# A change to a kernel

A Trainium2 kernel in raw Bass. Each change is traced through the code before it is run; then its result is given, and at the end why.

## The inputs

From the reference program:

~~~python
D_MODEL = 1024
BATCH = 1
SEQ = 256
DEPTH = 1
ML_HEADS = 4
ML_DQK = 128
ML_DV = 128
ML_W = ML_HEADS * ML_DQK
ML_CHUNK = 64
ML_CONV = 4
NSA_QH = 8
NSA_KVH = 2
NSA_DH = 64
NSA_GROUP = NSA_QH // NSA_KVH
NSA_W = NSA_QH * NSA_DH
NSA_KV_W = NSA_KVH * NSA_DH
CMP_BLOCK = 32
CMP_STRIDE = 16
CMP_HIDDEN = 256
SEL_BLOCK = 64
SEL_TOPN = 8
SEL_FORCE_BONUS = 1e4
WINDOW = 512
Q_BLOCK = 128
MEM_LEN = 256
MEM_HEADS = 4
MEM_DH = 128
MEM_W = MEM_HEADS * MEM_DH
N_EXPERTS = 32
TOP_K = 4
D_FF = D_MODEL
SWIGLU_ALPHA = 1.702
SWIGLU_LIMIT = 7.0
MOE_BLOCK = 256
N_BRANCH = 3
ROPE_THETA = 10000.0
EPS = 1e-6
NEG = -1e30
IN_SPLITS = (ML_W, ML_W, ML_HEADS * ML_DV, ML_HEADS * ML_DV, ML_HEADS, ML_HEADS,
             NSA_W, NSA_KV_W, NSA_KV_W, NSA_KV_W, NSA_KV_W, NSA_KV_W, NSA_KV_W, NSA_QH * 3,
             MEM_W, N_BRANCH * D_MODEL)
D_IN = sum(IN_SPLITS)
kernel_name = "hybrid_mlstm_nsa_memxattn_moe_block"
~~~

The reference program's inputs, by name, type and shape:

~~~text
x: float32 [1, 256, 1024]
mem: float32 [1, 256, 1024]
g_mix: float32 [1, 1024]
w_in: float32 [1, 1024, 6944]
ml_conv_w: float32 [1, 4, 1024]
ml_conv_b: float32 [1, 1024]
ml_b_i: float32 [1, 4]
ml_b_f: float32 [1, 4]
ml_g_out: float32 [1, 4, 128]
nsa_g_q: float32 [1, 64]
nsa_g_k: float32 [1, 3, 64]
cmp_pos_k: float32 [1, 32, 64]
cmp_w1_k: float32 [1, 32, 64, 256]
cmp_b1_k: float32 [1, 256]
cmp_w2_k: float32 [1, 256, 64]
cmp_pos_v: float32 [1, 32, 64]
cmp_w1_v: float32 [1, 32, 64, 256]
cmp_b1_v: float32 [1, 256]
cmp_w2_v: float32 [1, 256, 64]
g_mem: float32 [1, 1024]
w_mem_kv: float32 [1, 1024, 1024]
mem_g_q: float32 [1, 128]
mem_g_k: float32 [1, 128]
w_br_ml: float32 [1, 512, 1024]
w_br_nsa: float32 [1, 512, 1024]
w_br_mem: float32 [1, 512, 1024]
w_out: float32 [1, 1024, 1024]
g_ffn: float32 [1, 1024]
w_router: float32 [1, 1024, 32]
b_router: float32 [1, 32]
w_gu: float32 [1, 32, 1024, 2048]
b_gu: float32 [1, 32, 2048]
w_down: float32 [1, 32, 1024, 1024]
b_down: float32 [1, 32, 1024]
~~~

## The kernel

This version passes the check below. Parts that the changes do not touch are left out, as marked.

~~~python
from contextlib import ExitStack
import numpy as np
import concourse.bass as bass
from concourse import mybir
F32 = mybir.dt.float32
I32 = mybir.dt.int32
ALU = mybir.AluOpType
ACT = mybir.ActivationFunctionType
AX = mybir.AxisListType
P = 128
D = 1024
SEQ = 256
NT = SEQ // P
KT = D // P
NH_ML, DH_ML = 4, 128
QH, KVH, DH = 8, 2, 64
# ... lines 17 to 21 left out
NE, TOPK = 32, 4
SLOT_TOK = 32
ITEMS = NE + SEQ * TOPK // SLOT_TOK
PAIRS = ITEMS // 2
# ... lines 26 to 28 left out
AT_ORDER, AT_PACK, AT_LAST = NE, 2 * NE, 2 * NE + PAIRS
# ... lines 30 to 32 left out
UNSEL = -4096.0
# ... lines 34 to 36 left out
NSLOT = 6
SLOT = 4096
NSLOTS = 12
# ... lines 40 to 44 left out
SLOT_OF = {name: n % NSLOT for n, (name, _) in enumerate(CHUNKS)}
CHUNK_NO = {name: n for n, (name, _) in enumerate(CHUNKS)}
TRUNK_TURNS = [sum(slot == n for slot in SLOT_OF.values()) for n in range(NSLOT)]
FILLER = {0: [("pl00", -1), ("pl01", -1)], 1: [("pl10", -1)], 2: [("pl11", -1), ("bgn00", 0)], 3: [("bgn00", 1)],
          4: [("bgn01", 0), ("bgn01", 1)], 5: [("bgn10", 0)], 6: [("bgn10", 1), ("bgn11", 0)], 7: [("bgn11", 1)]}
# ... lines 50 to 57 stand in the diff
             "bgm10", "ST3", "MB3", "num2", "bgm11", "num3"]
# ... lines 59 to 74 left out
X1 = ["xT00", "xT10", "wo11", "xT01", "xT11"]
TAIL = ["lT", "lg", "count", "rank", "first", "rT", "it", "itw"]
BANK, TURN = {}, {}
for n, name in enumerate(JOBS + X1 + TAIL):
    if n < len(JOBS):
        BANK[name] = n % NB
# ... lines 81 to 88 stand in the diff
def const_table():
    parts, at = {}, 0
    cols = []
    def add(name, a):
        nonlocal at
        full = np.zeros((P, a.shape[1]), np.float32)
        full[:a.shape[0]] = a
        parts[name] = (at, a.shape[1])
        at += a.shape[1]
        cols.append(full)
    p = np.arange(P)
    add("iota", np.tile(np.arange(ITEMS, dtype=np.float32), (P, 1)))
    add("full", np.tile(np.arange(SLOT_TOK, SEQ, SLOT_TOK, dtype=np.float32), (P, 1)))
    add("pcol", p[:, None].astype(np.float32))
    n = np.arange(NE)
    key = (NE - 1 - n + np.where(n == 0, 1 << 20, 0) + np.where(n == 1, 1 << 19, 0)).astype(np.float32)
    add("key", np.tile(key, (P, 1)))
    add("seat", np.tile(np.array(SEATS, np.float32), (P, 1)))
# ... lines 107 to 120 stand in the diff
    def rope(pos):
# ... lines 122 to 126 left out
        add(f"sin{i}", s)
# ... lines 128 to 135 stand in the diff
    add("ones", np.ones((P, P), np.float32))
    return np.concatenate(cols, 1), parts
CONST, CPART = const_table()
FIRST = CPART["mhalf"][0], CPART["slots"][0]
LATE = CPART["mask256"][0]
KEPT = CPART["ident"][0] - LATE
VROWS = 92
# ... lines 143 to 145 left out
def hybrid_layer(nc, A, const, out):
    with ExitStack() as ctx:
        def sb(name, *shape, dt=F32):
            return ctx.enter_context(nc.sbuf_tensor(name, list(shape), dt))
        sems = {}
        def S(name):
# ... lines 152 to 160 stand in the diff
        pieces += [(None, spare), ("cst", CONST.shape[1] - LATE), ("gcol", KT)]
        mem = sb("mem", P, sum(n for _, n in pieces))
        where, a = {}, 0
        for name, n in pieces:
# ... lines 165 to 171 stand in the diff
        slot = [mem[:, a:a + SLOT] for a in slots_at]
        uT = where["uT"].rearrange("p (k t) -> p k t", k=KT)
        x_sb = where["x_sb"].rearrange("p (i d) -> p i d", i=NT)
        nkv = where["nkv"].rearrange("p (i n) -> p i n", i=NT)
# ... lines 176 to 182 stand in the diff
        rank_it = sb("rank_it", P, NT, ITEMS + 2)
        w_it = sb("w_it", P, NT, ITEMS)
        idx = sb("idx", 1, AT_LAST + 1, dt=I32)
        banks = [ctx.enter_context(nc.psum_tensor(f"bank{i}", [P, 512], F32)) for i in range(NB)]
        bank_full = [S(f"bank_full{i}") for i in range(NB)]
        bank_free = [S(f"bank_free{i}") for i in range(NB)]
        w_full = [S(f"w_full{i}") for i in range(NSLOTS)]
        def C(name):
            a, n = CPART[name]
            return late[:, a:a + n] if a < LATE else cst[:, a - LATE:a - LATE + n]
        def bank(job):
            return banks[BANK[job]]
        def arrived(eng, job):
            eng.wait_ge(bank_full[BANK[job]], TURN[job] + 1)
        def read(ins, job):
            return ins.then_inc(bank_free[BANK[job]], 1)
        def was_read(eng, job):
            eng.wait_ge(bank_free[BANK[job]], TURN[job] + 1)
        def mid(ap, n):
            return ap.unsqueeze(1).to_broadcast([ap.shape[0], n, ap.shape[1]])
        def last(ap, n):
            return ap.unsqueeze(2).to_broadcast([ap.shape[0], ap.shape[1], n])
        ident = C("ident")
        ones = C("ones")
        memn = sc[:, :].rearrange("p (i d) -> p i d", i=NT)
        un = cp[:, 0:2048].rearrange("p (i d) -> p i d", i=NT)
        memT = mT[:, :].rearrange("p (k t) -> p k t", k=KT)
        mergedT = mT[:, :].rearrange("p (k t) -> p k t", k=KT)
# ... lines 211 to 216 stand in the diff
        blk = vo[:, 1024:2048].rearrange("p (b m n) -> p b m n", b=2, m=16)
# ... lines 218 to 248 left out
        num = sp_[:, 1152:2184].rearrange("p (h i e) -> p h i e", h=4, i=NT)
        hml = sp_[:, 2184:3208].rearrange("p (i h e) -> p i h e", i=NT, h=4)
        Sn = [sp_[:, 800 * b:800 * b + 798] for b in range(2)]
# ... lines 252 to 258 stand in the diff
        xgT, xg_next = [sp_[:, 384 + 512 * n:896 + 512 * n].rearrange("p (c n) -> p c n", c=KT) for n in range(2)]
# ... lines 260 to 263 left out
        brow = [mq[:, 1024 + 512 * row:1536 + 512 * row] for row in range(2)]
        brow_in = (S("brow_even"), S("brow_odd"))
        lg = route[:, 0:64].rearrange("p (i e) -> p i e", i=NT)
# ... lines 267 to 276 left out
        seat = route[0:32, 284:285]
        Eit = sp_[0:32, 128:128 + ITEMS]
# ... lines 279 to 281 left out
        Hs = route[0:32, 488:488 + NE]
        AA = route[0:32, 520:521 + 2 * NE]
        pairs = route[0:32, 936:937]
        half, whole = route[0:32, 932:933], route[0:32, 934:935]
# ... lines 286 to 289 left out
        first, end = ends[:, 0:1], ends[:, 1:2]
        before = route[0:1, 752:752 + NE]
        nlast = route[0:1, 786:787]
        packs = route[0:1, 792:792 + ITEMS].rearrange("p (j g) -> p j g", g=2)
        packed = route[0:1, 856:856 + PAIRS]
        squares = sp_[:, 1152:2176]
        lTs = sp_[:, 640:640 + SEQ]
        ACC = [[banks[2 * i + h] for h in range(2)] for i in range(NT)]
        BG, BX, BH = banks[4], banks[5], [banks[6], banks[7]]
# ... lines 299 to 303 left out
        def slot_no(q, odd):
            return q if not odd else NSLOT + q if q < 4 else 6 + q
        def load_chunk(sp, e, q, odd):
            if q < 4:
                n, src = 2, w_gu[e].rearrange("(p c) n -> p c n", p=P)[:, 2 * q:2 * q + 2, :]
            else:
                n, src = 4, w_dn[e].rearrange("(p r) n -> p r n", p=P)[:, 4 * (q - 4):4 * (q - 4) + 4, :]
            n_slot = slot_no(q, odd)
            sp.dma_start(slot[n_slot].rearrange("p (c n) -> p c n", c=n), src).then_inc(w_full[n_slot], 16)
# ... lines 313 to 325 left out
        def _(sp):
# ... lines 327 to 345 left out
            def everywhere(dst, a):
                sp.dma_start(dst, a.partition_broadcast(P)).then_inc(S("bc_in"), 16)
            for n, (name, _) in enumerate(CHUNKS):
# ... lines 349 to 368 left out
                if n == 1:
                    for args in vec_rows:
                        load_rows(sp, *args)
                    sp.dma_start(cst[:, 0:FIRST[0] - LATE], const[:, LATE:FIRST[0]]).then_inc(S("cst_in"), 16)
                    sp.dma_start(cst[:, FIRST[1] - LATE:], const[:, FIRST[1]:]).then_inc(S("cst_in"), 16)
                    sp.dma_start(gcol, A["g_ffn"][0].rearrange("(p c) -> p c", c=KT)).then_inc(S("gcol_in"), 16)
                    everywhere(g_mk, A["mem_g_k"][0])
                    everywhere(g_mq, A["mem_g_q"][0])
# ... lines 377 to 383 stand in the diff
                    sp.dma_start(bif[:, 0:1], A["ml_b_i"].rearrange("a h -> h a")).then_inc(S("small_in"), 16)
                    sp.dma_start(bif[:, 1:2], A["ml_b_f"].rearrange("a h -> h a")).then_inc(S("small_in"), 16)
            sp.dma_start(wr, A["w_router"][0].rearrange("(c p) n -> p c n", p=P)).then_inc(S("wr_in"), 16)
            arrived(sp, "hv")
            load_chunk(sp, 1, 0, True)
            for q in (5, 0, 1):
                arrived(sp, ("bgn01", "bgn11", None, None, None, "pl11")[q])
# ... lines 391 to 401 stand in the diff
            load_chunk(sp, 1, 2, True)
            for q in (3, 4):
# ... lines 404 to 415 stand in the diff
                for q in range(4):
                    sp.wait_ge(S("gu_done"), f * 4 + (q + 1))
                    load_chunk(sp, ahead, q, not odd)
                    if q == 2:
                        sp.wait_ge(S("brow_used"), f + 1)
                        sp.dma_start(strips(brow[not odd]),
                                     b_gu[bass.ds(ahead, 1), :].rearrange("o (s n) -> (o s) n", s=4)).then_inc(brow_in[not odd], 16)
                for q in (4, 5):
                    sp.wait_ge(S("down_done"), f * 2 + (q - 3))
                    if q == 5 and final:
                        for h, sem in ((0, w_full[SLOT_ODD_LAST]), (1, S("last_half"))):
                            o = SLOT // 2 * h
                            src = w_dn[ahead].rearrange("(p r) n -> p (r n)", p=P)[:, SLOT + o:SLOT + o + SLOT // 2]
# ... lines 429 to 435 stand in the diff
            load_round(NE - 3, True)
            load_round(NE - 2, False, final=True)
            for i in range(NT):
                sp.wait_ge(S("left_out"), i + 1)
                sp.dma_start(out_t[:, i, 0:512], x2[:, i, 0:512]).then_inc(S("out_done"), 16)
            sp.wait_ge(S("out_done"), 16 * 2 * NT)
# ... lines 442 to 451 stand in the diff
            for c in range(16, 32, 4):
                power(st[:, c:c + 4])
            arrived(pool, "mv1")
            pool.dma_start(w2[:, 0], A["cmp_w2_k"][0].rearrange("(f p) d -> p f d", p=P)).then_inc(S("w2_in"), 16)
# ... lines 456 to 467 stand in the diff
            def begin(job):
                assert JOBS[at[0]] == job, (job, JOBS[at[0]])
                at[0] += 1
                if TURN[job] >= 1:
                    pe.wait_ge(bank_free[BANK[job]], TURN[job])
# ... lines 473 to 484 left out
            def tiles(a):
                return [a[:, k, :] for k in range(KT)]
            def natural(jobs, w, n, src=tiles(uT), kt=KT, c0=0):
                for i, job in jobs:
                    b = begin(job)
                    for k in range(kt):
                        mm = nc.tensor.matmul(b[:, 0:n], src[k][:, P * i:P * i + P], w[:, k, c0:c0 + n],
                                              start=k == 0, stop=k == kt - 1)
                    done(mm, job)
            def slot3(name, kt, n):
                return chunk(name)[:, 0:kt * n].rearrange("p (k n) -> p k n", k=kt)
# ... lines 496 to 517 left out
            mk_part(0, 1)
# ... lines 519 to 524 stand in the diff
            for i in range(NT):
                pe.wait_ge(S("x_norm"), i + 1)
# ... lines 527 to 533 stand in the diff
# ... lines 534 to 558 left out
                mm = nc.tensor.matmul(b[0:4, 256 * j:256 * j + 256], C("sum4")[:, 4 * j:4 * j + 4], gws, start=True, stop=True)
# ... lines 560 to 599 left out
                mm = nc.tensor.matmul(b[:, 24 * i:24 * i + 24], gws[:, P * i:P * i + P], C("sum4")[:, 8:32], start=True, stop=True)
# ... lines 601 to 670 left out
                    mm = nc.tensor.matmul(b[:, 32 * f:32 * f + 32], hidp[:, n, P * f:P * f + P], C("sum4"), start=True, stop=True)
# ... lines 672 to 814 left out
            for k in range(KT):
# ... lines 816 to 830 stand in the diff
# ... lines 831 to 834 left out
            def warm(b, n, a=cst[:, KEPT:KEPT + 320]):
                for _ in range(n):
                    nc.tensor.matmul(b[:, 0:a.shape[1]], ident, a, start=True, stop=True, skip_group_check=True)
# ... lines 838 to 844 stand in the diff
# ... lines 845 to 854 left out
            nc.tensor.matmul(b[:, 0:NE], C("strict"), sel[:, 0, :], start=True, stop=True)
# ... lines 856 to 874 stand in the diff
            for i in range(NT):
# ... lines 876 to 889 stand in the diff
                    mm = nc.tensor.matmul(b[:, ITEMS * i:ITEMS * i + ITEMS], wTs[0:NE, P * i:P * i + P], Eit,
# ... lines 891 to 909 stand in the diff
# ... lines 910 to 912 left out
                mm.then_inc(S("scattered"), 1)
# ... lines 914 to 930 left out
            def right_scatter(pairs):
# ... lines 932 to 934 left out
                for t in range(NT):
                    for hh, r in ((0, slice(64, P)), (1, slice(0, 64))):
# ... lines 937 to 965 stand in the diff
                    mm = nc.tensor.transpose(BX[:, 256 + P * t:256 + P * t + P], Gw[:, t].rearrange("p g n -> p (g n)"), ident)
# ... lines 967 to 976 left out
            def both_down(e, odd):
                for d in range(2):
                    down(d, e, odd)
            def either(seat_no, work):
                with pe.If((seat_no & 1) > 0):
                    work(1)
                with pe.Else():
                    work(0)
            def pair(j, first=False):
# ... lines 986 to 998 left out
                if not first:
                    pe.wait_ge(S("x_live"), j * 2 + 1)
                    two_up(left, 0)
                    pe.wait_ge(S("act_turned"), i)
                    pe.wait_ge(S("y_evac"), i - 1)
                    either(before, lambda odd: down(0, before, odd))
                pe.wait_ge(S("x_live"), j * 2 + 2)
                third_up(left, 0)
# ... lines 1007 to 1037 stand in the diff
            pe.wait_ge(S("y_evac"), last_pair * 2 + 1)
            pe.wait_ge(S("st_evac"), last_pair + 1)
            left_scatter()
            pe.wait_ge(S("act_turned"), last_pair * 2 + 2)
# ... lines 1042 to 1045 left out
        def _(act):
# ... lines 1047 to 1238 left out
            nc.scalar.activation(rTs, bank("rT")[0:NE, 0:256], ACT.Copy).then_inc(S("ranks_turned"), 1)
            copy("rT", wTs, bank("rT")[:, 256:512])
# ... lines 1241 to 1247 stand in the diff
                    ins = nc.scalar.activation(y_sb[64 * n:64 * n + 64, 512:1024], BG[64:P, :], ACT.Copy)
                ins.then_inc(S("y_evac"), 1)
            def weights(j):
                act.wait_ge(S("st_full"), j + 1)
                nc.scalar.activation(STs, BX[:, 256:512], ACT.Copy).then_inc(S("st_evac"), 1)
            def pair(j, first=False):
# ... lines 1254 to 1260 stand in the diff
            last_pair = act.value_load(idx[0:1, AT_LAST:], min_val=NE // 2 - 1, max_val=PAIRS - 1)
# ... lines 1262 to 1273 left out
        def _(dve):
            V = nc.vector
            counts = {}
            def step(ins, name="dve"):
                counts[name] = counts.get(name, 0) + 1
                ins.then_inc(S(name), 1)
                dve.wait_ge(S(name), counts[name])
            def step_read(ins, job):
                read(ins, job)
                was_read(dve, job)
            def rstd(dst, src, n):
                step(V.tensor_scalar(dst, src, 1.0 / n, EPS, ALU.mult, ALU.add), "mean_ready")
                dve.wait_ge(S("rstd_done"), counts["mean_ready"])
# ... lines 1287 to 1307 left out
            arrived(dve, "vec2T")
# ... lines 1309 to 1315 stand in the diff
            step(V.memset(pre[:, :, 0:3], 0.0), "pad_zero")
            def head_norm(x, ss, g, hd, sq, nh):
                step(V.tensor_reduce(ss, sq, AX.X, ALU.add))
                rstd(ss, ss, hd)
                step(V.tensor_tensor(x, x, last(ss, hd), ALU.mult))
                return V.tensor_tensor(x, x, mid(g, nh), ALU.mult)
# ... lines 1322 to 1328 left out
            for n in range(2):
                for j in range(4 * n, 4 * n + 4):
# ... lines 1331 to 1333 left out
                    for a in range(1, CONV):
                        col = vcol[:, 16 + 8 * a + j:17 + 8 * a + j]
                        ins = V.scalar_tensor_tensor(out=qk[:, j, :], in0=pre[:, j, a:a + SEQ], scalar=col, in1=qk[:, j, :],
# ... lines 1337 to 1414 left out
# ... lines 1415 to 1433 stand in the diff
            step(V.tensor_tensor(h2, h2, osig, ALU.mult), "hml_ready")
# ... lines 1435 to 1456 left out
            kn = ksq[0:30, 128:192].unsqueeze(1)
# ... lines 1458 to 1464 stand in the diff
                    job = f"{name}{n // 2}{n % 2}"
# ... lines 1466 to 1533 left out
            for h in range(2):
                if h == 1:
                    x1_part(1, 1)
# ... lines 1537 to 1548 stand in the diff
# ... lines 1549 to 1561 left out
            for i in range(NT):
                ins = V.scalar_tensor_tensor(out=cum[:, i, :], in0=cum[:, i, :], scalar=float(TOPK), in1=eqv[:, i, :],
# ... lines 1564 to 1569 left out
# ... lines 1570 to 1576 stand in the diff
            V.tensor_scalar(over, cb[0:NE, 0:NE], cb[0:NE, 32:33], None, ALU.is_gt)
            step_read(V.tensor_scalar(cntc, C("full")[0:NE, :], cb[0:NE, 33:34], None, ALU.is_lt), "count")
# ... lines 1579 to 1582 left out
            step(V.scalar_tensor_tensor(out=over, in0=n32, scalar=place, in1=C("seat")[0:NE, :], op0=ALU.is_equal, op1=ALU.mult))
# ... lines 1584 to 1586 left out
            rk = rank_it[:, :, 0:NE]
            arrived(dve, "rank")
# ... lines 1589 to 1595 stand in the diff
# ... lines 1596 to 1604 left out
# ... lines 1605 to 1614 stand in the diff
                return table[:, :, bass.ds(j * 2, 2)].unsqueeze(3).to_broadcast([P, NT, 2, n])
            def slots(n):
# ... lines 1617 to 1619 left out
            def weighted(j):
                V.tensor_tensor(Gw, slots(64), of_pair(rank_it, j, 64), ALU.is_equal).then_inc(S("Gw_made"), 1)
# ... lines 1622 to 1624 left out
# ... lines 1625 to 1638 stand in the diff
# ... lines 1639 to 1651 left out
            def pair(j, first=False, final=False):
# ... lines 1653 to 1660 left out
                if not final:
                    dve.wait_ge(S("g_evac"), j + 1)
# ... lines 1663 to 1674 stand in the diff
# ... lines 1675 to 1691 left out
    arrays, A = {}, {}
# ... lines 1693 to 1695 left out
        A[name] = nc.dram_tensor(f"in_{name}", a.shape, mybir.dt.from_np(a.dtype), kind="ExternalInput").ap()
# ... lines 1697 to 1702 left out
~~~

## The check

Each version is built for the chip and then run in the instruction-level simulator with its race detector on. The run must end, and the outputs must be finite and agree with the reference within bounds. A version can fail by a data race, a semaphore race, a deadlock, NaN or inf, wrong values, a read of memory that it has not written, or a refusal by the build. The simulator fills memory that was never written with NaN and refuses most reads of bytes that still belong to an earlier tile. The race detector takes semaphore waits and drains, with what follows from them, as order. Queue order serves between TensorE's matmuls and transposes, except in the row-tile case below; on another engine it does not order a compute instruction's write after an earlier compute instruction's read, whatever the distance. It also counts as data races, when nothing orders them, two engines on one PSUM bank and 32-partition quadrant, reads included; two matmuls from different row tiles of one tiling mode into one bank and quadrant; and two Pool instructions in which different Q7 cores both read or both write the same 16 partitions, the cores being counted from each operand's start partition. A wait on an engine's compute instruction covers its earlier compute instructions. Most reads of SBUF or PSUM bytes last written under another tensor's name are refused, padding included.

## Change 1, to the kernel above

~~~diff
--- before.py
+++ after.py
@@ -50,8 +50,8 @@
 def job_order():
     four = [f"{a}{b}" for a in range(2) for b in range(2)]
     jobs = ["vecT", "memT00", "memT01", "mk0", "mk1", "memT10", "memT11"]
-    jobs += ["vec2T"] + [f"uT{x}" for x in four]
-    jobs += ["mv0", "mv1", "mq0", "mq1", "qk0", "qk1", "qk2", "qk3"]
+    jobs += ["mv0", "vec2T"] + [f"uT{x}" for x in four]
+    jobs += ["mv1", "mq0", "mq1", "qk0", "qk1", "qk2", "qk3"]
     jobs += ["mkT0", "mkT1", "v0", "v1", "gw", "mqT0", "mqT1", "gif", "ms0", "ms1", "o0", "o1", "gT"]
     jobs += ["mP0", "mP1", "ms2", "ms3", "nq0", "mo0", "mP2", "mP3", "nq1", "mo1", "ngate"]
     jobs += ["ST0", "MB0", "bgm00", "ST1", "MB1", "num0", "bgm01", "ST2", "MB2", "num1",
@@ -81,8 +81,8 @@
     elif name == "wo11":
         BANK[name] = 0
     else:
-        at = [x for x in X1 + TAIL if x != "wo11"].index(name)
-        BANK[name] = 4 + (at + 1) % 4
+        BANK[name] = {"xT00": 5, "xT10": 6, "xT01": 7, "xT11": 4, "lT": 5, "lg": 6, "count": 7, "rank": 4,
+                      "first": 5, "rT": 7, "it": 5, "itw": 4}[name]
     TURN[name] = sum(BANK[other] == BANK[name] for other in list(BANK)[:-1])
 JOBS += X1 + TAIL
 assert len(BANK) == len(JOBS)
@@ -107,14 +107,18 @@
     later = [m > PAD_AT for m in range(NE + 1)]
     add("later", np.tile(np.array(later[:NE] + later[1:], np.float32), (P, 1)))
     add("pack", np.tile(np.float32(NE) ** np.arange(2, dtype=np.float32), (P, 1)))
+    add("strict", (p[:, None] < p[None, :]).astype(np.float32))
+    add("sum32", np.tile(np.eye(32, dtype=np.float32), (4, 1)))
+    add("scale", np.full((P, NE), float(NE), np.float32))
+    add("nhalf", np.full((P, 1), -0.5, np.float32))
     causal = np.where(p[None, :] > p[:, None], np.float32(NEG), np.float32(0)).astype(np.float32)
     add("mask256", np.concatenate([np.zeros((P, P), np.float32), causal], 1))
     add("upper", (p[:, None] <= p[None, :]).astype(np.float32))
-    add("strict", (p[:, None] < p[None, :]).astype(np.float32))
     ends = np.arange(NCMP) * CMP_STRIDE + CMP_BLOCK - 1
     ok = np.stack([ends[None, :] <= (p + P * i)[:, None] for i in range(NT)], 1)
     add("cmp01", ok.astype(np.float32).reshape(P, -1))
     add("cmpadd", np.where(ok, np.float32(0), np.float32(NEG)).astype(np.float32).reshape(P, -1))
+    add("sum4", np.tile(np.eye(32, dtype=np.float32), (4, 1)))
     half = DH // 2
     inv = np.power(10000.0, (-np.arange(half, dtype=np.float32) / np.float32(half)).astype(np.float64))
     inv = inv.astype(np.float32)
@@ -128,8 +132,6 @@
     c, s = rope(np.tile(ends, KVH))
     add("cosc", c)
     add("sinc", s)
-    add("sum4", np.tile(np.eye(32, dtype=np.float32), (4, 1)))
-    add("scale", np.full((P, NE), float(NE), np.float32))
     add("mhalf", np.full((P, 8), -0.5, np.float32))
     add("ident", np.eye(P, dtype=np.float32))
     add("slots", np.tile(np.arange(SLOT_TOK, dtype=np.float32), (P, 2)))
@@ -152,9 +154,9 @@
             if name not in sems:
                 sems[name] = ctx.enter_context(nc.semaphore(name))
             return sems[name]
-        pieces = [("sp_", 3712), (None, 512), ("x_sb", 2048), ("ring", NSLOT * SLOT), ("qk", 2048), ("vo", 2056),
-                  ("cp", 8 * (SEQ + 3)), ("nqr", 1024), ("nkv", NT * 512), ("bg1", 2048), ("bg0", 2048), ("mT", 2048),
-                  ("uT", 2048), ("kcv", 158), ("vcol", 8 + VROWS), ("bcg", 288), ("st", 176),
+        pieces = [("sp_", 3712), (None, 512), ("uT", 2048), ("ring", NSLOT * SLOT), ("qk", 2048), ("vo", 2056),
+                  ("cp", 8 * (SEQ + 3)), ("nqr", 1024), ("nkv", NT * 512), ("bg1", 2048), ("bg0", 2048), ("x_sb", 2048), ("mT", 2048),
+                  ("kcv", 158), ("vcol", 8 + VROWS), ("bcg", 256),
                   ("gsb", NT * 24), ("bif", 2), ("wr", KT * NE)]
         spare = SLOT_LAST + SLOT - sum(n for _, n in pieces) - KEPT
         assert spare >= 0
@@ -165,7 +167,8 @@
             where[name] = mem[:, a:a + n]
             a += n
         sp_, qk, vo, mT, cp, nqr, bg0, bg1 = [where[x] for x in ("sp_", "qk", "vo", "mT", "cp", "nqr", "bg0", "bg1")]
-        kcv, vcol, bcg, st, cst, gcol = [where[x] for x in ("kcv", "vcol", "bcg", "st", "cst", "gcol")]
+        kcv, vcol, bcg, cst, gcol = [where[x] for x in ("kcv", "vcol", "bcg", "cst", "gcol")]
+        st = sb("st", P, 160)
         qk = qk.rearrange("p (j t) -> p j t", j=8)
         ring = where["ring"].rearrange("p (s n) -> p s n", n=SLOT)
         slots_at = [LOOP_SP + SLOT * (n + 1) for n in range(10)] + [LOOP_SP, SLOT_LAST]
@@ -176,7 +179,7 @@
         gsb = where["gsb"].rearrange("p (i n) -> p i n", i=NT)
         wr = where["wr"].rearrange("p (k n) -> p k n", k=KT)
         bif = where["bif"][0:4, :]
-        late = sp_[:, 896:896 + LATE]
+        late = sp_[:, 192:192 + LATE]
         route = sp_[:, 1232:2176]
         sc = sb("sc", P, 2048)
         mq = sb("mq", P, 2048)
@@ -211,6 +214,7 @@
         mkv = sc[:, :].rearrange("p (i d) -> p i d", i=NT)
         pre = cp[:, :].rearrange("p (j t) -> p j t", j=8)
         x2 = sc[:, :].rearrange("p (i d) -> p i d", i=NT)
+        x1T = sc[:, :].rearrange("p (k t) -> p k t", k=KT)
         vaug = vo[:, 0:NT * 4 * 129].rearrange("p (i h e) -> p i h e", i=NT, h=4)
         osig = vo[:, 1032:2056].rearrange("p (i n) -> p i n", i=NT)
         k2 = vo[:, 0:1024].rearrange("p (b h t) -> p b h t", b=2, h=2)
@@ -252,7 +256,8 @@
         PTn = [sp_[:, 1600 + 1024 * b:2624 + 1024 * b] for b in range(2)]
         g_q, g_k = bcg[:, 0:64], bcg[:, 64:256]
         g_ml, g_mq, g_mk = bg1[:, 1280:1792], bg1[:, 1792:1920], bg1[:, 1920:2048]
-        b_r = bcg[:, 256:288]
+        b_r = sp_[:, 192 + LATE:192 + LATE + NE]
+        assert 192 + LATE + NE <= 640
         r_f, r_B, r_g, r_M, r_nm = (rows[:, 256 * n:256 * n + 256] for n in range(5))
         Gm = sp_[:, 0:128].rearrange("p (i g n) -> p i g n", i=NT, g=2)
         STs = sp_[:, 128:384]
@@ -377,7 +382,6 @@
                     everywhere(g_q, A["nsa_g_q"][0])
                     everywhere(g_k, A["nsa_g_k"][0].rearrange("b d -> (b d)"))
                     everywhere(g_ml, A["ml_g_out"][0].rearrange("b d -> (b d)"))
-                    everywhere(b_r, A["b_router"][0])
                 if n == 5:
                     sp.dma_start(wgw[:, :, 0:8], w_in[:, C_IF:C_IF + 8].rearrange("(c p) n -> p c n", p=P)).then_inc(S("small_in"), 16)
                     sp.dma_start(wgw[:, :, 8:32], w_in[:, C_NG:C_NG + 24].rearrange("(c p) n -> p c n", p=P)).then_inc(S("small_in"), 16)
@@ -391,11 +395,13 @@
                 load_chunk(sp, 0, q, False)
             arrived(sp, "nv3")
             load_chunk(sp, 1, 1, True)
+            load_chunk(sp, 1, 4, True)
             arrived(sp, "pn11")
             load_chunk(sp, 0, 2, False)
             for e in range(2):
                 sp.dma_start(strips(brow[e]), b_gu[e:e + 1, :].rearrange("o (s n) -> (o s) n", s=4)).then_inc(brow_in[e], 16)
             sp.dma_start(late, const[:, 0:LATE]).then_inc(S("late_in"), 16)
+            sp.dma_start(b_r, A["b_router"][0].partition_broadcast(P)).then_inc(S("late_in"), 16)
             for g in range(4):
                 sp.dma_start(b_dn[32 * g:32 * g + 32, :], A["b_down"][0][:, 512 * (g % 2):512 * (g % 2) + 512]).then_inc(S("bdn_in"), 16)
             sp.wait_ge(S("merged"), 8)
@@ -404,12 +410,10 @@
                 arrived(sp, f"wo{q - 3}1")
                 load_chunk(sp, 0, q, False)
             arrived(sp, "lT")
-            load_chunk(sp, 1, 3, True)
+            load_chunk(sp, 1, 5, True)
             arrived(sp, "rank")
             sp.wait_ge(S("x2_ready"), 2)
-            load_chunk(sp, 1, 4, True)
-            sp.wait_ge(S("wts_ready"), 1)
-            load_chunk(sp, 1, 5, True)
+            load_chunk(sp, 1, 3, True)
             def load_round(n, odd, final=False):
                 f = sp.value_load(idx[0:1, bass.ds(n, 1)], min_val=0, max_val=ITEMS - 1)
                 ahead = sp.value_load(idx[0:1, bass.ds(n + (AT_ORDER + 1), 1)], min_val=0, max_val=NE - 1)
@@ -429,7 +433,7 @@
                             sp.dma_start(slot[SLOT_ODD_LAST][:, o:o + SLOT // 2], src).then_inc(sem, 16)
                     else:
                         load_chunk(sp, ahead, q, not odd)
-            sp.wait_ge(S("idx_ready"), 1)
+            sp.wait_ge(S("order_ready"), 1)
             with sp.Fori(0, NE // 2 - 2) as r:
                 load_round(r * 2 + 1, True)
                 load_round(r * 2 + 2, False)
@@ -442,10 +446,10 @@
         @block.gpsimd
         def _(pool):
             powers = [0]
-            def power(ap):
+            def power(ap, half="mhalf"):
                 powers[0] += 1
                 pool.wait_ge(S("mean_ready"), powers[0])
-                nc.gpsimd.tensor_tensor(ap, ap, C("mhalf")[0:ap.shape[0], 0:ap.shape[1]], ALU.pow).then_inc(S("rstd_done"), 1)
+                nc.gpsimd.tensor_tensor(ap, ap, C(half)[0:ap.shape[0], 0:ap.shape[1]], ALU.pow).then_inc(S("rstd_done"), 1)
             pool.wait_ge(S("first_in"), 16)
             for c in range(8, 12):
                 power(st[:, c:c + 1])
@@ -456,12 +460,13 @@
             pool.dma_start(w2[:, 1], A["cmp_w2_v"][0].rearrange("(f p) d -> p f d", p=P)).then_inc(S("w2_in"), 16)
             for c in (128, 136):
                 power(st[:, c:c + 8])
-            power(st[:, 168:176])
+            power(st[:, 111:119])
             for c in range(144, 152, 2):
                 power(st[:, c:c + 2])
-            power(st[0:30, 152:153])
+            power(st[0:30, 119:120])
+            pool.wait_ge(S("late_in"), 32)
             for c in (12, 13):
-                power(st[:, c:c + 1])
+                power(st[:, c:c + 1], "nhalf")
         @block.tensor
         def _(pe):
             at = [0]
@@ -519,6 +524,7 @@
             for n in range(1, 4):
                 for i in range(NT):
                     mk_part(n, i)
+            natural([(0, "mv0")], slot3("mv", KT, 512), 512, src=tiles(memT))
             pe.wait_ge(S("vec_in"), 16 * len(vec_rows))
             b = begin("vec2T")
             done(nc.tensor.transpose(b[:, 0:VROWS], vec, ident[0:VROWS, 0:VROWS]), "vec2T")
@@ -527,7 +533,7 @@
                 for h in range(2):
                     transposes(f"uT{i}{h}", [(P * k, un[:, i, P * (4 * h + k):P * (4 * h + k) + P]) for k in range(4)])
             pe.wait_ge(S("cst_in"), 32)
-            natural([(i, f"mv{i}") for i in range(NT)], slot3("mv", KT, 512), 512, src=tiles(memT))
+            natural([(1, "mv1")], slot3("mv", KT, 512), 512, src=tiles(memT))
             for x in ("00", "01", "10", "11"):
                 was_read(pe, f"uT{x}")
             natural([(i, f"mq{i}") for i in range(NT)], slot3("mq", KT, 512), 512)
@@ -816,15 +822,44 @@
                 g = k % 4
                 for i in range(NT):
                     was_read(pe, f"xT{i}{k // 4}")
-                mm = nc.tensor.matmul(b[32 * g:32 * g + 32, 0:SEQ], wr[:, k, :], uT[:, k, :], start=k < 4, stop=k >= 4)
+                mm = nc.tensor.matmul(b[32 * g:32 * g + 32, 0:SEQ], wr[:, k, :], x1T[:, k, :], start=k < 4, stop=k >= 4)
             done(mm, "lT")
             was_read(pe, "lT")
+            pe.wait_ge(S("late_in"), 32)
             b = begin("lg")
             for i in range(NT):
-                mm = nc.tensor.matmul(b[:, NE * i:NE * i + NE], lTs[:, P * i:P * i + P], C("sum4"), start=True, stop=True)
+                mm = nc.tensor.matmul(b[:, NE * i:NE * i + NE], lTs[:, P * i:P * i + P], C("sum32"), start=True, stop=True)
             done(mm, "lg")
             for name in ("pn00", "pn01", "pn10", "pn11", "wo00", "wo01", "wo10", "wo11"):
                 was_read(pe, name)
+            def gather_part(b, c, o, g):
+                n = g.shape[2]
+                for t in range(NT):
+                    mm = nc.tensor.matmul(b[:, o:o + n], x2[:, t, P * c:P * c + P], g[:, t], start=t == 0, stop=t == NT - 1)
+                return mm
+            def bias(n, row):
+                for s in range(4):
+                    p = 32 * s
+                    mm = nc.tensor.matmul(BH[n][p:p + 32, :], ones[p:p + 1, 0:32], brow[row][p:p + 1, :],
+                                          start=False, stop=False, skip_group_check=True)
+                mm.then_inc(S("brow_used"), 1)
+            def trunk_turns(n_slot):
+                return TRUNK_TURNS[n_slot] if n_slot < NSLOT else 0
+            def landed(q, e, odd):
+                n_slot = slot_no(q, odd)
+                pe.wait_ge(w_full[n_slot], e * 8 + (8 if odd else 16 * (trunk_turns(n_slot) + 1)))
+                return slot[n_slot]
+            def up(q, e, n, odd):
+                w = landed(q, e, odd).rearrange("p (c n) -> p c n", c=2)
+                for c in range(2):
+                    k = 2 * q + c
+                    if k == 5:
+                        pe.wait_ge(brow_in[odd], e * 8 + (8 if odd else 16))
+                    for s in range(4):
+                        mm = nc.tensor.matmul(BH[n][32 * s:32 * s + 32, :], xgT[:, k, 32 * n:32 * n + 32],
+                                              w[:, c, 512 * s:512 * s + 512], start=k == 0, stop=k == KT - 1,
+                                              skip_group_check=True)
+                mm.then_inc(S("gu_done"), 1)
             def keep_x1(i, hh):
                 nc.tensor.matmul(ACC[i][hh][:, :], ident, x_sb[:, i, 512 * hh:512 * hh + 512],
                                  start=True, stop=False, skip_group_check=True)
@@ -838,7 +873,6 @@
             for i in range(NT):
                 for hh in range(2):
                     keep_x1(i, hh)
-            pe.wait_ge(S("late_in"), 16)
             pe.wait_ge(S("sel_ready"), 1)
             b = begin("count")
             key, scale = C("key")[0:1, :], C("scale")
@@ -856,19 +890,25 @@
             nc.tensor.matmul(b[:, NE:2 * NE], ones, sel[:, 0, :], start=True, stop=False)
             done(nc.tensor.matmul(b[:, NE:2 * NE], C("strict"), sel[:, 1, :], start=False, stop=True), "rank")
             was_read(pe, "lg")
-            warm(bank("rT"), 3)
+            warm(BH[0], 3)
             pe.wait_ge(S("seats_ready"), 1)
             b = begin("first")
             done(nc.tensor.matmul(b[0:NE, 0:2 * NE + 1], nit.to_broadcast([NE, NE]), AA, start=True, stop=True), "first")
-            pe.wait_ge(S("rank_ready"), 1)
+            was_read(pe, "rank")
+            pe.wait_ge(S("x2_ready"), 2)
+            pe.wait_ge(S("G_left"), 1)
+            for c in range(4):
+                gather_part(BG, c, 32 * c, Gm[:, :, 0, :])
+            nc.tensor.matmul(BG[0:1, 256:256 + NE], C("pcol")[0:NE, :], Hs, start=True, stop=True).then_inc(S("left_full"), 1)
             b = begin("rT")
             for i in range(NT):
                 nc.tensor.transpose(b[0:NE, P * i:P * i + P], rank_it[:, i, 0:NE], ident)
             for g in range(4):
                 nc.tensor.matmul(b[32 * g:32 * g + 32, 256:384], w_it[:, g // 2, 0:NE], ident, start=True, stop=True)
             done(nc.tensor.matmul(b[0:NE, 384:512], w_it[:, 1, 0:NE], ident, start=True, stop=True), "rT")
-            was_read(pe, "count")
-            warm(bank("it"), 3)
+            was_read(pe, "lg")
+            pe.wait_ge(S("x_live"), 1)
+            up(0, 0, 0, 0)
             pe.wait_ge(S("ranks_turned"), 1)
             pe.wait_ge(S("items_ready"), 1)
             b = begin("it")
@@ -876,14 +916,13 @@
                 o = ITEMS * i
                 nc.tensor.matmul(b[:, o:o + ITEMS], rTs[:, P * i:P * i + P], Eit, start=True, stop=False)
                 nc.tensor.matmul(b[:, o:o + ITEMS], ones[0:NE, :], Ait, start=False, stop=True)
-            nc.tensor.matmul(b[0:1, 2 * ITEMS:3 * ITEMS], seat, Eit, start=True, stop=True)
-            mm = nc.tensor.matmul(b[0:1, 3 * ITEMS:3 * ITEMS + NE], C("pcol")[0:NE, :], Hs, start=True, stop=True)
+            mm = nc.tensor.matmul(b[0:1, 2 * ITEMS:3 * ITEMS], seat, Eit, start=True, stop=True)
             done(mm, "it")
+            up(1, 0, 0, 0)
             was_read(pe, "rT")
             pe.wait_ge(S("bdn_in"), 16 * 4)
             add_b_down()
-            for name in ("rank", "first"):
-                was_read(pe, name)
+            pe.wait_ge(S("order_ready"), 1)
             def item_weights():
                 b = begin("itw")
                 for i in range(NT):
@@ -891,19 +930,10 @@
                                           start=True, stop=True)
                 done(mm, "itw")
                 assert at[0] == len(JOBS)
-            def gather_part(b, c, o):
-                for t in range(NT):
-                    mm = nc.tensor.matmul(b[:, o:o + 64], x2[:, t, P * c:P * c + P], Gm[:, t].rearrange("p g n -> p (g n)"),
-                                          start=t == 0, stop=t == NT - 1)
-                return mm
-            def first_gather(half):
-                for c in range(4):
-                    mm = gather_part((BX, BG)[half], 4 * half + c, 64 * c)
-                mm.then_inc(S("g_full"), 1)
             def gather(j):
                 pe.wait_ge(S("G_ready"), j + 1)
                 for c in range(KT):
-                    mm = gather_part(BX, c, 64 * c)
+                    mm = gather_part(BX, c, 64 * c, Gm.rearrange("p i g n -> p i (g n)"))
                 mm.then_inc(S("g_full"), 1)
             def scatter():
                 for t in range(NT):
@@ -937,29 +967,6 @@
                         mm = nc.tensor.matmul(ACC[t][hh][:, :], STs[r, P * t:P * t + P],
                                               y_sb[r, 512 * hh:512 * hh + 512], start=False, stop=True, skip_group_check=True)
                         mm.then_inc(S("sum_ready"), 1)
-            def bias(n, row):
-                for s in range(4):
-                    p = 32 * s
-                    mm = nc.tensor.matmul(BH[n][p:p + 32, :], ones[p:p + 1, 0:32], brow[row][p:p + 1, :],
-                                          start=False, stop=False, skip_group_check=True)
-                mm.then_inc(S("brow_used"), 1)
-            def trunk_turns(n_slot):
-                return TRUNK_TURNS[n_slot] if n_slot < NSLOT else 0
-            def landed(q, e, odd):
-                n_slot = slot_no(q, odd)
-                pe.wait_ge(w_full[n_slot], e * 8 + (8 if odd else 16 * (trunk_turns(n_slot) + 1)))
-                return slot[n_slot]
-            def up(q, e, n, odd):
-                w = landed(q, e, odd).rearrange("p (c n) -> p c n", c=2)
-                for c in range(2):
-                    k = 2 * q + c
-                    if k == 5:
-                        pe.wait_ge(brow_in[odd], e * 8 + (8 if odd else 16))
-                    for s in range(4):
-                        mm = nc.tensor.matmul(BH[n][32 * s:32 * s + 32, :], xgT[:, k, 32 * n:32 * n + 32],
-                                              w[:, c, 512 * s:512 * s + 512], start=k == 0, stop=k == KT - 1,
-                                              skip_group_check=True)
-                mm.then_inc(S("gu_done"), 1)
             def turn_weights(j):
                 pe.wait_ge(S("Gw_ready"), j + 1)
                 for t in range(NT):
@@ -1007,31 +1014,34 @@
                 if not first:
                     either(before, lambda odd: down(1, before, odd))
                 either(left, lambda odd: up(3, left, 0, odd))
-                if not first:
+                if first:
+                    pe.wait_ge(S("x_right"), 1)
+                else:
                     pe.wait_ge(S("st_evac"), j)
                 gather(j + 1)
+                pe.wait_ge(S("act_turned"), i + 1)
                 if not first:
                     pe.wait_ge(S("y_evac"), i)
+                either(left, lambda odd: both_down(left, odd))
+                if not first:
                     scatter()
-                pe.wait_ge(S("act_turned"), i + 1)
-                either(left, lambda odd: both_down(left, odd))
                 two_up(right, 1)
                 pe.wait_ge(S("g_evac"), j + 1)
                 turn_weights(j)
                 third_up(right, 1)
                 either(right, lambda odd: up(3, right, 1, odd))
-            pe.wait_ge(S("x2_ready"), 2)
+            item_weights()
             pe.wait_ge(S("G_ready"), 1)
-            first_gather(0)
-            item_weights()
-            pe.wait_ge(S("x_live"), 1)
-            up(0, 0, 0, 0)
+            was_read(pe, "it")
+            for c in range(4):
+                mm = gather_part(BX, c, 32 * c, Gm[:, :, 1, :])
+            mm.then_inc(S("g_full"), 1)
             was_read(pe, "itw")
-            first_gather(1)
-            up(1, 0, 0, 0)
+            for c in range(4):
+                mm = gather_part(BG, 4 + c, 64 * c, Gm.rearrange("p i g n -> p i (g n)"))
+            mm.then_inc(S("g_full"), 1)
             pe.wait_ge(S("idx_ready"), 1)
             last_pair = pe.value_load(idx[0:1, AT_LAST:], min_val=NE // 2 - 1, max_val=PAIRS - 1)
-            was_read(pe, "it")
             pair(0, first=True)
             with pe.Fori(1, last_pair + 1) as j:
                 pair(j)
@@ -1241,7 +1251,9 @@
             def gates(i):
                 act.wait_ge(S("g_clip"), i + 1)
                 nc.scalar.activation(sg, gt, ACT.Sigmoid, scale=ALPHA).then_inc(S("g_sig"), 1)
-            def results(i, n, last=False):
+            def results(i, n, scattered=None, last=False):
+                if scattered is not None:
+                    act.wait_ge(S("scattered"), scattered)
                 act.wait_ge(S("down_done"), i * 2 + 2)
                 ins = nc.scalar.activation(y_sb[64 * n:64 * n + 64, 0:512], BG[0:64, :], ACT.Copy)
                 if not last:
@@ -1254,7 +1266,7 @@
                 if not first:
                     results(j * 2 - 1, 1)
                 gates(j * 2)
-                results(j * 2, 0)
+                results(j * 2, 0, None if first else j)
                 weights(j)
                 gates(j * 2 + 1)
             act.wait_ge(S("idx_ready"), 1)
@@ -1309,7 +1321,7 @@
             step_read(V.tensor_copy(vcol[:, 8:8 + VROWS], bank("vec2T")[:, 0:VROWS]), "vec2T")
             turned_in("uT", uT, 8)
             dve.wait_ge(S("cst_in"), 32)
-            dve.wait_ge(S("bc_in"), 16 * 6)
+            dve.wait_ge(S("bc_in"), 16 * 5)
             step(V.tensor_scalar(g_q, g_q, DH ** -0.5, None, ALU.mult))
             step(V.tensor_scalar(g_mq, g_mq, DH_MEM ** -0.5, None, ALU.mult))
             arrived(dve, "uT11")
@@ -1415,19 +1427,19 @@
             for h in range(NH_ML):
                 was_read(dve, f"num{h}")
             dve.wait_ge(S("expm"), 1)
-            den = st[:, 160:168].rearrange("p (i h) -> p i h", i=NT)
+            den = st[:, 152:160].rearrange("p (i h) -> p i h", i=NT)
             nd = num[:, :, :, P].rearrange("p h i -> p i h")
             step(V.scalar_tensor_tensor(out=den, in0=nd, scalar=-1.0, in1=nd, op0=ALU.mult, op1=ALU.max))
-            step(V.tensor_tensor(st[:, 160:168], st[:, 160:168], st[:, 64:72], ALU.max))
-            step(V.reciprocal(st[:, 160:168], st[:, 160:168]))
-            for i in range(NT):
-                ins = V.tensor_tensor(hml[:, i], num[:, :, i, 0:P], last(st[:, 160 + 4 * i:164 + 4 * i], P), ALU.mult)
+            step(V.tensor_tensor(st[:, 152:160], st[:, 152:160], st[:, 64:72], ALU.max))
+            step(V.reciprocal(st[:, 152:160], st[:, 152:160]))
+            for i in range(NT):
+                ins = V.tensor_tensor(hml[:, i], num[:, :, i, 0:P], last(st[:, 152 + 4 * i:156 + 4 * i], P), ALU.mult)
             step(ins, "h_div")
             dve.wait_ge(S("h_sq"), 1)
             hv = hml.rearrange("p i h e -> p (i h) e")
-            step(V.tensor_reduce(st[:, 168:176], sp_[:, 0:1024].rearrange("p (a e) -> p a e", e=P), AX.X, ALU.add))
-            rstd(st[:, 168:176], st[:, 168:176], DH_ML)
-            step(V.tensor_tensor(hv, hv, last(st[:, 168:176], P), ALU.mult))
+            step(V.tensor_reduce(st[:, 111:119], sp_[:, 0:1024].rearrange("p (a e) -> p a e", e=P), AX.X, ALU.add))
+            rstd(st[:, 111:119], st[:, 111:119], DH_ML)
+            step(V.tensor_tensor(hv, hv, last(st[:, 111:119], P), ALU.mult))
             h2 = hml.rearrange("p i h e -> p i (h e)")
             step(V.tensor_tensor(h2, h2, mid(g_ml, NT), ALU.mult))
             was_read(dve, "o1")
@@ -1458,7 +1470,7 @@
             step_read(V.tensor_copy(ksq[0:30, 128:192], bank("kc")[0:30, 0:DH]), "kc")
             ksq1 = ksq[0:30, 192:256].unsqueeze(1)
             step(V.tensor_tensor(ksq1, kn, kn, ALU.mult))
-            step(head_norm(kn, st[0:30, 152:153], g_k[0:30, 0:DH], DH, ksq1, 1))
+            step(head_norm(kn, st[0:30, 119:120], g_k[0:30, 0:DH], DH, ksq1, 1))
             step(rope([kcn[0:30, DH * u:DH * u + DH].unsqueeze(1) for u in range(2)], kn, C("cosc"), C("sinc"), 1), "kc_roped")
             def merge(name, gates, first, parts=range(4)):
                 for n in parts:
@@ -1537,12 +1549,13 @@
                 for i in range(NT):
                     job = f"xT{i}{h}"
                     arrived(dve, job)
-                    read(V.tensor_tensor(uT[:, 4 * h:4 * h + 4, P * i:P * i + P],
+                    read(V.tensor_tensor(x1T[:, 4 * h:4 * h + 4, P * i:P * i + P],
                                          bank(job)[:, :].rearrange("p (k t) -> p k t", k=4),
                                          last(vcol[:, 92 + 4 * h:96 + 4 * h], P), ALU.mult), job)
             for i in range(NT):
                 dve.wait_ge(S("sumsq"), 5 + i)
                 rstd(st[:, 12 + i:13 + i], st[:, 4 + i:5 + i], D)
+            dve.wait_ge(S("late_in"), 32)
             arrived(dve, "lg")
             for i in range(NT):
                 ins = V.scalar_tensor_tensor(out=lg[:, i, :], in0=bank("lg")[:, NE * i:NE * i + NE], scalar=st[:, 12 + i:13 + i],
@@ -1570,7 +1583,6 @@
             step(V.tensor_reduce(st[:, 122:124], wts, AX.X, ALU.add))
             step(V.reciprocal(st[:, 122:124], st[:, 122:124]))
             step(V.tensor_tensor(wts, wts, last(st[:, 122:124], NE), ALU.mult), "wts_ready")
-            dve.wait_ge(S("late_in"), 16)
             step(V.memset(AA[:, 2 * NE:], 1.0))
             arrived(dve, "count")
             cb = bank("count")
@@ -1589,7 +1601,9 @@
             V.tensor_scalar(Hs, n32, seat, None, ALU.is_equal)
             step_read(V.scalar_tensor_tensor(out=rk, in0=bank("rank")[:, 0:64].rearrange("p (i e) -> p i e", i=2), scalar=-UNSEL,
                                              in1=sel, op0=ALU.add, op1=ALU.mult), "rank")
-            step(V.tensor_scalar(rk, rk, UNSEL, None, ALU.add), "rank_ready")
+            step(V.tensor_scalar(rk, rk, UNSEL, None, ALU.add))
+            V.tensor_tensor(Gm[:, :, 0, :], mid(C("slots")[:, 0:SLOT_TOK], NT), rank_it[:, :, 0:1].to_broadcast([P, NT, SLOT_TOK]),
+                            ALU.is_equal).then_inc(S("G_left"), 1)
             arrived(dve, "first")
             total = bank("first")[0:NE, 2 * NE:2 * NE + 1]
             V.tensor_scalar(half, total, 0.5, None, ALU.mult)
@@ -1605,10 +1619,17 @@
             V.tensor_scalar(Ait, k, first, -float(SLOT_TOK), ALU.subtract, ALU.mult)
             step(V.scalar_tensor_tensor(out=Eit, in0=k, scalar=end, in1=Eit, op0=ALU.is_lt, op1=ALU.mult))
             step(V.tensor_tensor(Ait, Ait, Eit, ALU.mult), "items_ready")
+            def gathered(dst, b, g, sem):
+                n = dst.shape[2]
+                V.tensor_tensor(dst, b.rearrange("p (c n) -> p c n", n=n), last(g, n), ALU.mult).then_inc(sem, 1)
+            dve.wait_ge(S("gcol_in"), 16)
+            dve.wait_ge(S("left_full"), 1)
+            gathered(xgT[:, 0:4, 0:32], BG[:, 0:128], gcol[:, 0:4], S("x_live"))
             V.tensor_scalar(nlast, pairs[0:1, :], -1.0, None, ALU.add)
             step(V.tensor_scalar(before, starts[0:1, 0:NE], -1.0, None, ALU.add))
             V.tensor_copy(idx[0:1, AT_LAST:], nlast)
-            step(V.tensor_copy(idx[0:1, 0:NE], before))
+            V.tensor_copy(idx[0:1, AT_ORDER:AT_ORDER + NE], BG[0:1, 256:256 + NE])
+            step(V.tensor_copy(idx[0:1, 0:NE], before), "order_ready")
             arrived(dve, "it")
             step(V.tensor_copy(rank_it[:, :, 0:ITEMS], bank("it")[:, 0:2 * ITEMS].rearrange("p (i k) -> p i k", i=2)))
             def of_pair(table, j, n):
@@ -1625,14 +1646,11 @@
             seat_row = bank("it")[0:1, 2 * ITEMS:3 * ITEMS].rearrange("p (j g) -> p j g", g=2)
             step(V.tensor_tensor(packs, seat_row, mid(C("pack")[0:1, :], PAIRS), ALU.mult))
             step(V.tensor_reduce(packed, packs, AX.X, ALU.add))
-            step(V.scalar_tensor_tensor(out=packed[:, 1:], in0=seat_row[:, 0:PAIRS - 1, 1], scalar=float(NE * NE), in1=packed[:, 1:],
-                                        op0=ALU.mult, op1=ALU.add))
-            step_read(V.tensor_copy(idx[0:1, AT_ORDER:AT_ORDER + NE], bank("it")[0:1, 3 * ITEMS:3 * ITEMS + NE]), "it")
+            step_read(V.scalar_tensor_tensor(out=packed[:, 1:], in0=seat_row[:, 0:PAIRS - 1, 1], scalar=float(NE * NE),
+                                             in1=packed[:, 1:], op0=ALU.mult, op1=ALU.add), "it")
             step(V.tensor_copy(idx[0:1, AT_PACK:AT_PACK + PAIRS], packed), "idx_ready")
             def go_live(half):
                 V.tensor_copy(xgT[:, 4 * half:4 * half + 4, :], xg_next[:, 4 * half:4 * half + 4, :]).then_inc(S("x_live"), 1)
-            def gathered(dst, b, g, sem):
-                V.tensor_tensor(dst, b.rearrange("p (c n) -> p c n", n=64), last(g, 64), ALU.mult).then_inc(sem, 1)
             def activate(i, n, live=False):
                 dve.wait_ge(S("gu_done"), i * 4 + 4)
                 h = BH[n][:, :].rearrange("p (f two) -> p f two", two=2)
@@ -1663,12 +1681,11 @@
                     dve.wait_ge(S("gu_done"), j * 8 + 6)
                     go_live(0)
                 activate(j * 2 + 1, 1, live=not final)
-            dve.wait_ge(S("gcol_in"), 16)
             last_pair = dve.value_load(idx[0:1, AT_LAST:], min_val=NE // 2 - 1, max_val=PAIRS - 1)
-            dve.wait_ge(S("g_full"), 1)
-            gathered(xgT[:, 0:4, :], BX[:, 0:256], gcol[:, 0:4], S("x_live"))
             arrived(dve, "itw")
             step_read(V.tensor_copy(w_it[:, :, :], bank("itw")[:, 0:2 * ITEMS].rearrange("p (i k) -> p i k", i=2)), "itw")
+            dve.wait_ge(S("g_full"), 1)
+            gathered(xgT[:, 0:4, 32:64], BX[:, 0:128], gcol[:, 0:4], S("x_right"))
             dve.wait_ge(S("g_full"), 2)
             gathered(xgT[:, 4:8, :], BG[:, 0:256], gcol[:, 4:8], S("x_live"))
             onehot(1)
~~~

### Trace

1. Hunks in order.
 - `job_order`: mv0 moves ahead of vec2T and uT.
 - `BANK`: a table for X1 and TAIL (lT 5, lg 6, count 7, rank 4, first 5, rT 7, it 5, itw 4).
 - `const_table`: strict, sum32, scale and nhalf go before mask256, and sum4 moves. LATE grows.
 - `pieces`: uT takes x_sb's place and x_sb goes before mT, bcg shrinks to 256, and st becomes its own tensor of 160 columns.
 - `late` moves from column 896 of sp_ to column 192, and b_r follows it. New view x1T lies on sc.
 - SP: b_r is loaded under late_in. Odd chunks 3, 4, 5 are reordered, and the rounds wait on order_ready.
 - Pool: half operand nhalf, st columns renumbered, late_in wait.
 - PE: mv split, x1T, sum32; `up`, `bias` and `landed` move earlier; a left gather goes into BG; the first `up` calls come earlier; scatter goes after down.
 - ACT: scattered wait in `results`.
 - DVE: st columns, G_left, an early `gathered` into xgT, order_ready, x_right.

2. Banks. first (5) follows lT (5). rT (7) follows count (7), and `begin` waits for the read count of the turn before. `warm(BH[0], 3)` writes bank 6 after `was_read(pe, "lg")`. The left gather writes BG, bank 4, after `was_read(pe, "rank")`. itw, also bank 4, starts after `pe.wait_ge(S("order_ready"), 1)`, whose producer is a DVE step after both DVE reads of BG. BX, bank 5, gets the right half after `was_read(pe, "it")`. The PSUM page's bank-and-quadrant rule is kept at these places.

3. New constants: loaded before use? SP puts `late` and `b_r` on late_in, 32 in all. Pool, PE and DVE each wait for 32, the full sum of both DMAs, before nhalf, sum32 or b_r. That closes the partial-count concern of the DMA page.

4. Layout of the late table, from the order of `add` calls: iota 64 (ITEMS = 32 + 256*4/32 = 64) at 0; full 7 (32 to 224) at 64; pcol 1 at 71; key 32 at 72; seat at 104. The width of seat is `len(SEATS)`, whose line is left out. C("seat")[0:NE, :] is an operand of the instruction that writes `over`, which `cb[0:NE, 0:NE]` makes 32 wide, so seat is 32. Then later 64 at 136; pack 2 at 200; strict 128 at 202; sum32 at 330; scale at 362; nhalf at 394; LATE = 395. The new assert gives 192 + 395 + 32 = 619 <= 640, so it holds. A 64-wide seat would make it 651 and break it, which agrees with 32.

5. Positions in sp_ with `late = sp_[:, 192:192 + LATE]`: iota 192-255, full 256-262, pcol 263, key 264-295, seat 296-327, later 328-391, pack 392-393, strict 394-521, sum32 522-553, scale 554-585, nhalf 586, b_r 587-618. Eit is 128-191 and Gm 0-127, so both are clear. lTs is 640-895, clear as well.

6. xgT is `sp_[:, 384 + 512 * n:896 + 512 * n]` with n = 0, eight chunks of 64. So xgT[:, 0:4, 0:32] is columns 384-415, 448-479, 512-543 and 576-607, on all 128 partitions. Does it destroy a late constant that is still needed? Strict, scale, sum32 and pcol have PE readers that come before the matmul that increments left_full, and DVE waits for that before writing. Nhalf is read by Pool before rstd_done, which `rstd` waits for. b_r is consumed with lg. Pack remains.

7. Pack sits at 392-393, inside 384-415. The write is `gathered(xgT[:, 0:4, 0:32], BG[:, 0:128], gcol[:, 0:4], S("x_live"))`, on DVE, before `arrived(dve, "it")`. The read is `step(V.tensor_tensor(packs, seat_row, mid(C("pack")[0:1, :], PAIRS), ALU.mult))`, after `arrived(dve, "it")`. C picks late because 200 < LATE. No printed line copies pack elsewhere. Before the change pack was at 896 + 200 = 1096, which xgT (384-895) does not touch. So partition 0's pair (1, 32) is replaced by gathered activations: slots 8 and 9 of the first expert, chunk 0. The intervening steps order the write before the read, so the loss happens on every schedule.

8. Consequence. `packed` should be s0 + 32*s1 + 1024*previous. It becomes s0*g0 + s1*g1 + 1024*previous, with g0 and g1 ordinary activation values, fractional and of either sign. It is copied to int32 at AT_PACK and idx_ready is raised. The decoding in `pair` is left out, but `left`, `right` and `before` must come from there, since pack's base is NE and the third digit is weighted NE*NE.

9. What these seats drive. `landed` waits for `w_full[n_slot]` at `e * 8 + (8 if odd else ...)`. With items of seats 2 and 3 the sum is 2*g0 + 3*g1 + 1024, where 1024 + 2 + 96 was meant. A negative small part such as -2 gives 1022: left 30, right 31. The PE then waits for w_full near 30*8 or 31*8 + 8 = 256, while SP loads later seats only after `S("gu_done")` counts that the same PE must produce. Neither goes on. A small positive part gives right = 0: the PE takes the even slots with an already satisfied wait, while SP may be reloading them. That is a possible data race or wrong weights. A later pair, with seats up to 31, can again yield a seat too far ahead. A register outside its `value_load` bounds is another possible end.

10. Remaining places. Gm's left half is written before G_left and read by PE after `pe.wait_ge(S("G_left"), 1)`. The right half of xgT is covered by x_right before the second gather. Moving scatter behind down is met by `act.wait_ge(S("scattered"), scattered)` before y_sb is overwritten. SP's order_ready covers both idx ranges it reads, since the DVE step comes after both copies. The st columns 111:119 and 119:120 have neighbours in left-out lines and are not judged.

11. Weighing: the overwritten pack constant is certain and comes before the pair loop. It spoils the seat numbers used as wait targets and slot choices. The likeliest first effect is a PE wait for a weight turn that SP cannot load until the PE advances, hence a hang. A slot race, an out-of-bounds register or plain wrong values are the alternatives, depending on the data. The forecast is failure by deadlock.

Verdict before the run: it deadlocks (chance of passing: 6 in 100).

### Result

The version failed with a data race.

~~~text
RaceCondition: Single-core race (core 0)
READ(mem) without proper synchronization with prior op WRITE(mem) that updates w_full0 to 96, but this READ only waited on w_full0 >= 80. The prior op is SDMA packets on HWDGE queue of SP (qSPDynamicHW) engines 0,1,2,3,4,5,6,7,8,9,10,11,12,13,14,15 (#72 on engine 0).
Prior Instruction I-204 :  SP DMACopy out=[dt.float32@mem_set+6272:[[51656, 128], [1, 4096]], R64[SP_bcreg0_lo:SP_bcreg0_hi]] in=[dt.float32@in_w_gu_set:R[SP_tmp_202][[16384, 128], [1, 4096]], R64[SP_bcreg0_lo:SP_bcreg0_hi]] queue=qSPDynamicHW mode=Copy oob_is_err=True cce_op=AluOpType.bypass single_packet=False ant_dge_precooked=True  update:S[w_full0]+=16
Current Instruction I-2113 :  PE Matmult wait:S[w_full0]>=R[PE_tmp_2110] out=[dt.float32@bank7_set:[[512, 32], [1, 512]]] in=[dt.float32@mem_set+6272:[[51656, 128], [1, 512]], dt.float32@mem_set+416:[[51656, 128], [1, 32]]] start_tensor_calc=True stop_tensor_calc=False tile_size=(128, 32) tile_position=(0, 0) 
~~~

## Trying a fix

Steps 6 to 9 found this: `pack` at 392-393 is overwritten, and step 9 names the stale even slot. The PE operand at 416 is the right half of `xgT`, into bank7. It waits for `w_full0` >= 80, likely seat 0, while SP's reload raises it to 96.

~~~diff
--- before.py
+++ after.py
@@ -107,7 +107,7 @@
     later = [m > PAD_AT for m in range(NE + 1)]
     add("later", np.tile(np.array(later[:NE] + later[1:], np.float32), (P, 1)))
-    add("pack", np.tile(np.float32(NE) ** np.arange(2, dtype=np.float32), (P, 1)))
     add("strict", (p[:, None] < p[None, :]).astype(np.float32))
     add("sum32", np.tile(np.eye(32, dtype=np.float32), (4, 1)))
+    add("pack", np.tile(np.float32(NE) ** np.arange(2, dtype=np.float32), (P, 1)))
     add("scale", np.full((P, NE), float(NE), np.float32))
     add("nhalf", np.full((P, 1), -0.5, np.float32))
~~~

`strict` becomes 392-519, `sum32` 520-551 and `pack` 552-553. The early left gather skips 544-575, and the right gather that fills them follows the read of `pack` on DVE. LATE stays 395, so no space total moves. `strict` and `sum32` are still read before `left_full`. A left-out writer of 552-553 is unlikely. The main risk is a later fault in the reordered pair loop, which the wrong seats hid. Chance of passing: 80 in 100.

The patched version passed the check.

The run confirms that `pack` at 552-553 keeps its weights until DVE reads them; the patched version was not run on a chip. It cures the fault, adds no wait and takes back no hunk. Seat 0 and the absence of another writer there rest on left-out lines. `later`, at 328-391, still meets the early write at 384-391: its reader is not printed, and its order is worth checking. No hunk was tested alone.

## Why change 1 failed

The rule is that a constant's columns may be overwritten only after its last read. Before the change two things protected `pack`. Its columns lay outside `xgT`; they lay inside `xg_next`, which starts at 896 and serves the later gathers. The first `gathered` also stood after the `idx_ready` step in DVE's order, so the weights had already been used. The change took both away. A chip would be harmed: the code overwrites the seat weights in order, and PE can read expert weights that are being replaced.

The trace in hindsight. Steps 5 to 8 reached the real cause. Step 9 and step 11 chose the wrong first effect. Step 9 worked the second pair, "2*g0 + 3*g1 + 1024", and assumed a negative small part, without running the first pair. If that pair is seats 0 and 1, seat 0 contributes nothing, so g1 alone decides, and a result of 0 gives right 0 with the seat-0 threshold, already met. `load_round(r * 2 + 1, True)` refills the even slots from `idx[0:1, 0:NE]` and AT_ORDER, which `pack` never touches, so SP reloads slot 0 as soon as `gu_done` allows, whatever seat PE decoded. Step 9 named this race and step 11 ranked it as an alternative.

Step 9 also gave "30*8" for an even seat and dropped `16 * (trunk_turns(n_slot) + 1)`. Step 6 put the reader of `pcol` before the matmul that increments left_full, but that matmul is itself the reader; column 263 is not written by the early gather, so nothing follows from it. Step 6 said only pack remains, but `later` (328-391) also meets 384-415, and its reader is not printed. The patched version keeps that overlap and passes.

To carry over. When a constant table moves under a buffer that is now written earlier, check each constant's columns against each write and its last reader. If a damaged value chooses a wait target, run the first trip before naming the symptom: a target too low can race, and one too high can hang.
